# A change to a kernel

A Trainium2 kernel in Tile. Each change is traced through the code before it is run; then its result is given, and at the end why.

## The inputs

From the reference program:

~~~python
D_MODEL = 1024
BATCH = 1
SEQ = 2048
DEPTH = 1
GRID_W = 64
CTX_LEN = 256
N_MIXERS = 2
N_A_LAYERS = (DEPTH + N_MIXERS - 1) // N_MIXERS
N_B_LAYERS = DEPTH // N_MIXERS
EPS = 1e-6
HG_EXPAND = 128
HG_HEADS = D_MODEL // HG_EXPAND
HG_DK = HG_EXPAND
HG_DV = D_MODEL // HG_HEADS
HG_F = HG_HEADS * HG_DK
CHUNK = 64
D_RNN = D_MODEL
LRU_BLOCKS = 4
LRU_BW = D_RNN // LRU_BLOCKS
LRU_CONV_W = 4
LRU_C = 8.0
D_FF = 2816
FFN_CONV_W = 3
kernel_name = "hybrid_hgrn2_rglru_convffn_prefix_dit"
_drawn_inputs = setup_inputs
def setup_inputs(seed: int = 0) -> dict:
    key = jax.random.key(seed)
    ks = iter(jax.random.split(key, 32))
    nrm = lambda shape, s: jax.random.normal(next(ks), shape, jnp.float32) * s
    D = D_MODEL
    a0 = jax.random.uniform(next(ks), (N_B_LAYERS, 2, D_RNN), jnp.float32, 0.9, 0.999)
    sig = a0 ** (1.0 / LRU_C)
    lam = jnp.log(sig) - jnp.log1p(-sig)
    return {
        "x": nrm((BATCH, SEQ, D), 1.0),
        "c": nrm((BATCH, D), 1.0),
        "ctx": nrm((BATCH, CTX_LEN, D), 1.0),
        "c_ctx": nrm((D,), 1.0),
        "w_ada": nrm((DEPTH, D, 6 * D), D ** -0.5),
        "b_ada": nrm((DEPTH, 6 * D), 0.02),
        "norm_g": 1.0 + nrm((DEPTH, 2, D), 0.02),
        "hg_w_in": nrm((N_A_LAYERS, D, 5 * D), D ** -0.5),
        "hg_lb_logits": nrm((N_A_LAYERS + 1, 2, HG_F), 0.1),
        "hg_gnorm": 1.0 + nrm((N_A_LAYERS, HG_DV), 0.02),
        "hg_w_out": nrm((N_A_LAYERS, D, D), D ** -0.5),
        "lru_w_in": nrm((N_B_LAYERS, D, 2 * D_RNN), D ** -0.5),
        "lru_conv_w": nrm((N_B_LAYERS, LRU_CONV_W, D_RNN), LRU_CONV_W ** -0.5),
        "lru_conv_b": nrm((N_B_LAYERS, D_RNN), 0.02),
        "lru_wa": nrm((N_B_LAYERS, 2, LRU_BLOCKS, LRU_BW, LRU_BW), LRU_BW ** -0.5),
        "lru_ba": nrm((N_B_LAYERS, 2, D_RNN), 0.02),
        "lru_wx": nrm((N_B_LAYERS, 2, LRU_BLOCKS, LRU_BW, LRU_BW), LRU_BW ** -0.5),
        "lru_bx": nrm((N_B_LAYERS, 2, D_RNN), 0.02),
        "lru_lambda": lam,
        "lru_w_out": nrm((N_B_LAYERS, D_RNN, D), D_RNN ** -0.5),
        "ffn_w_up": nrm((DEPTH, D, 2 * D_FF), D ** -0.5),
        "ffn_conv_w": nrm((DEPTH, FFN_CONV_W, 2 * D_FF), FFN_CONV_W ** -0.5),
        "ffn_conv_b": nrm((DEPTH, 2 * D_FF), 0.02),
        "ffn_w_down": nrm((DEPTH, D_FF, D), D_FF ** -0.5),
        "final_g": 1.0 + nrm((D,), 0.02),
    }
def setup_inputs(seed=0):
    import zlib
    import numpy as np
    out = dict(_drawn_inputs(seed))
    spreads = {}
    factors = {'ctx': 8.0,
     'c_ctx': 6.804,
     'norm_g': 3.368,
     'hg_lb_logits': 8.0,
     'hg_gnorm': 4.748,
     'ffn_conv_b': 5.261,
     'final_g': 2.82}
    for name, (base, spread) in spreads.items():
        noise = np.random.default_rng([zlib.crc32(name.encode()), seed]).standard_normal(out[name].shape)
        drawn = base * np.exp(spread * noise) if base else spread * noise
        out[name] = __import__('jax').numpy.asarray(drawn.astype(out[name].dtype))
    for name, factor in factors.items():
        out[name] = (out[name] * factor).astype(out[name].dtype)
    return out
~~~

## The kernel

This version passes the check below. Parts that the changes do not touch are left out, as marked.

~~~python
import heapq
import numpy as np
from contextlib import ExitStack, contextmanager
import concourse.bass as bass
import concourse.tile as tile
import concourse.bacc as bacc
from concourse import mybir
from concourse.bass_utils import run_bass_kernel_spmd
F32 = mybir.dt.float32
F32R = mybir.dt.float32r
BF16 = mybir.dt.bfloat16
U32 = mybir.dt.uint32
AF = mybir.ActivationFunctionType
OP = mybir.AluOpType
AX = mybir.AxisListType
PSUM = bass.MemoryType.PSUM
DRAM = bass.MemoryType.DRAM
D = 1024
T = 2048
TC = 256
NH = 8
KT = 8
# ... lines 23 to 26 left out
HALF = T // 2
HT = NT // 2
# ... lines 29 to 32 left out
UT = 4
NS = 4 * UT
SEG = 33
def body(ctx, tc, a, out):
    nc = tc.nc
    pe, act, dve, pool, sp = nc.tensor, nc.scalar, nc.vector, nc.gpsimd, nc.sync
    cst = ctx.enter_context(tc.tile_pool(name="cst", bufs=1))
    dr = ctx.enter_context(tc.tile_pool(name="dr", bufs=1, space=DRAM))
# ... lines 41 to 51 left out
    def small(name, shape=(128, 8), dt=F32):
        return cst.tile(list(shape), dt, name=name)
# ... lines 54 to 59 left out
    def split(h, l, src):
        i = act.activation(h, src, AF.Copy)
        j = dve.tensor_tensor(l, src, h.bitcast(F32), OP.subtract)
        return i.ins, j.ins
    @contextmanager
    def behind_of(pair):
        with tc.issue_after(pair[0]), tc.issue_after(pair[1]):
            yield
# ... lines 68 to 73 left out
    def pool_(stack, name, bufs=1, **kw):
# ... lines 75 to 81 left out
        squared.append(act.activation(junk, xt, AF.Square, accum_out=ss).ins)
# ... lines 83 to 90 left out
    def normalize(xt, junk, stp, after=()):
# ... lines 92 to 136 left out
    cv_d = [dr.tile([128, 2, 2, 128], F32, name=f"cv{i}") for i in range(NH // 2)]
# ... lines 138 to 140 left out
    w_d = [[dr.tile([128, 2 * D], F32, name=f"w{h}{ty}") for ty in (1, 2)] for h in range(NH)]
# ... lines 142 to 149 left out
    def ticking():
        clock, agenda, asked = [0], [], []
        def at(when, f):
            heapq.heappush(agenda, (when, len(asked), f))
            asked.append(when)
# ... lines 155 to 157 left out
        def tick():
            clock[0] += 1
            run(clock[0])
        return clock, at, run, tick
    class Blocks:
        def __init__(self, ring, eng=pool):
            self.ring, self.w, self.eng = ring, {}, eng
# ... lines 165 to 168 left out
        def sums(self, eng, s1, s2):
# ... lines 170 to 172 left out
            self.src.update(S1=s1, S2=s2)
# ... lines 174 to 181 left out
        def split(self, n, w=None):
            if n in self.w:
                return
            if n == "S3" and n not in self.src:
                self.sum3(self.eng)
            if n == "S4" and n not in self.src:
                self.sum4("S2", self.eng)
            if w is None:
                w = self.ring()
            self.w[n] = w
            return split(w[:, 0], w[:, 1], self.src[n])
# ... lines 193 to 198 left out
    def early():
# ... lines 200 to 209 left out
        clock, at, run, tick = ticking()
        def ring():
# ... lines 212 to 218 left out
        def half_tile(tag, bufs, name=None):
            return pb.tile([128, UT, 128], F32, name=name or tag, tag=tag, bufs=bufs)
        def flat(x):
            return x.rearrange("p a b -> p (a b)")
# ... lines 223 to 232 left out
        def turn_tok(tp, ts, ks):
            for i, k in enumerate(ks):
                for j, t in enumerate(ts):
                    pe.transpose(tp[:, i, j], staged[t][:, k * 128:(k + 1) * 128], ident)
        silv = sil.rearrange("p (two k) -> p k two", two=2)
        silp = flat(half_tile("out", 4, "silp"))[:, 0:KT * 32].rearrange("p (k n) -> p k n", k=KT)
# ... lines 239 to 247 left out
        vb = [Blocks(ring) for _ in range(4)]
        def raw_v(p):
            raw = []
            for i in range(2):
# ... lines 252 to 255 left out
                sp.dma_start(r, a["w_in"][2 * p + i, 3])
# ... lines 257 to 286 left out
        with tc.issue_after(squared[-1]):
            made = vb[0].split("A11")
        m2 = flat(half_tile("out", 4, "m2"))
# ... lines 290 to 306 left out
        def split_ctx(g):
            b = cxt[:, g // 2, :, :, 2 * (g % 2):2 * (g % 2) + 2]
            return split(b[:, :, 0], b[:, :, 1], hmc[g].rearrange("p k s n -> p s k n"))
        made = evict_ctx(0)
        for f, g in ((evict_ctx, 1), (split_ctx, 0), (evict_ctx, 2), (split_ctx, 1),
                     (vb[0].split, "A12"), (evict_ctx, 3), (split_ctx, 2), (split_ctx, 3)):
# ... lines 313 to 326 left out
        def w_aside(p):
            for i, n in enumerate(("A21", "A22")):
                then(vb[p].split, n, aside[:, 2 * (p == 1) + i])
        def w_main(p):
            for n in ("A11", "A12"):
                if n not in vb[p].w:
                    then(vb[p].split, n, aside[:, 2 + (n == "A12")] if p == 3 else None)
# ... lines 334 to 337 left out
        def unit0(k):
# ... lines 339 to 343 left out
            return split(b[:, :, 0], b[:, :, 1], hm)
        hm1 = {}
        def unit1(k):
# ... lines 347 to 350 left out
            if k >= 4:
                b = block(1, 1)[:, :, :, k % 4]
                return split(b[:, :, 0], b[:, :, 1], hm)
            b = lp.tile([128, UT, 2, 128], F32R, name="stg", tag="stg", bufs=1)
            made = split(b[:, :, 0], b[:, :, 1], hm)
# ... lines 356 to 368 left out
        def put_split(n, j, src):
            split(rhs[n][:, :, 0, j], rhs[n][:, :, 1, j], src)
        def context_row(p, i, z):
            for kh, n in enumerate(("A21", "A22") if i else ("A11", "A12")):
                w = vb[p].w[n]
                for k in range(4):
                    h, l = [cxt[:, kh, :, x, k] for x in range(2)]
                    first, last = kh == k == 0, kh == 1 and k == 3
                    pe.matmul(z, w[:, 0, k], h, start=first, stop=False, skip_group_check=True)
# ... lines 378 to 380 left out
        def turned_out(o, dst, after=8):
# ... lines 382 to 387 left out
            at(clock[0] + after, turn)
# ... lines 389 to 395 left out
        for k in range(KT):
            at(clock[0] + 38 + 4 * k, lambda k=k: then(unit0, k))
        for p in range(4):
# ... lines 399 to 405 left out
            if p == 2:
                at(clock[0] + 4, lambda: norms(range(HT + UT, HT + UT + 2)))
                at(clock[0] + 14, lambda: norms(range(HT + UT + 2, NT)))
# ... lines 409 to 414 left out
        c0 = clock[0]
# ... lines 416 to 423 left out
        def finished(g, p, i, u, o, z=None):
            h, t0 = p.h + i, HT * g + UT * u
            if p.ty != 3:
                act.activation(o, o if z is None else z, AF.Silu)
                sp.dma_start(stashed(t0, UT, 3, h) if p.ty else q_d[h][t0 // UT], o)
            else:
                if z is not None:
                    act.activation(o, z, AF.Copy)
                turned_out(o, v_d[h][t0 // UT])
# ... lines 433 to 459 left out
        def raw_tiles(x):
            if not x:
                return [p.tile([128, 2, 4, 128], F32, name="raw", tag=tag, bufs=2 if p is rawp else 1)
# ... lines 463 to 466 left out
        def load_raws(pairs, x):
            tiles = raw_tiles(x) if isinstance(x, bool) else [raw_tiles(True)[i] for i in x]
            for p in pairs:
                p.raws([tiles.pop(0) for _ in range(2)])
                for i, r in enumerate(p.raw):
                    sp.dma_start(r.rearrange("p i k n -> p (i k n)"), a["w_in"][p.h + i, p.ty])
        class Heads(Blocks):
            def __init__(self, ty, h, eng):
                super().__init__(ring, eng)
                self.ty, self.h, self.z, self.summed = ty, h, {}, False
            def first_half(self, tile):
                sp.dma_start(tile, a["w_in"][self.h, self.ty])
                self.src = dict(zip(("A11", "A12"), (tile.rearrange("p (i k n) -> p i k n", i=2, k=4)[:, i]
                                                     for i in range(2))))
            def prepare(self, n):
# ... lines 482 to 486 left out
                self.split(LEFT[n])
        todo = []
        vs = [Heads(3, 2 * i, dve) for i in range(4)]
        for p, b in zip(vs, vb):
            p.w.update({n: b.w[n] for n in ("A11", "A12")})
# ... lines 492 to 495 left out
        for i in (0, 2):
            todo += [(1, p, n) for n in ("B11", "B21") for p in vs[i:i + 2]]
        todo += [(1, p, n) for n in ("B11", "B21") for p in gs[0:2]]
        todo.append((1, gs[2], "B11"))
        loads = {len(todo) - 5: (vs[0:2], False)}
        todo += [(1, p, n) for n in FACTORS[2:] for p in vs[0:2]]
        todo.insert(-9, (1, gs[2], "B21"))
        loads[len(todo) - 11] = [gs[2]], (0, 1)
        loads[len(todo) - 10] = [vs[2]], (2, 3)
        todo += [(1, gs[2], n) for n in FACTORS[2:]]
        loads[len(todo) - 4] = [vs[3]], (0, 1)
        todo += [(1, p, n) for n in FACTORS[2:] for p in vs[2:4]]
        loads[len(todo) - 6] = gs[0:2], False
        todo += [(1, p, n) for n in FACTORS[2:] for p in gs[0:2]]
        qs = [Heads(0, h, dve) for h in range(0, NH, 2)]
        loads[len(todo) - 9] = qs[0:2], True
        todo += [(1, p, n) for n in FACTORS for p in qs[0:2]]
        loads[len(todo) - 12] = qs[2:4], False
        todo += [(1, p, n) for n in FACTORS for p in qs[2:4]]
        turn_over = len(todo)
        for i, (ty, h) in enumerate(((3, 0), (3, 4), (4, 0), (4, 4), (0, 0), (0, 4))):
            both = [Heads(ty, h, pool), Heads(ty, h + 2, pool)]
            loads[len(todo) - 12] = both, i % 2 == 0
            todo += [(0, p, n) for n in FACTORS for p in both]
        last_use = {}
        for i, (g, p, n) in enumerate(todo):
# ... lines 522 to 538 left out
        def side_tokens(j, now):
# ... lines 540 to 549 left out
            def load():
                for u in range(2):
                    t = UT * u + j
                    sp.dma_start(xs[u], a["x"][t * 128:(t + 1) * 128])
# ... lines 554 to 570 left out
            load()
            at(now, norm)
            for i, (u, g) in enumerate(((0, 0), (0, 1), (1, 0), (1, 1))):
# ... lines 574 to 578 left out
        spare = []
        def spare_raw():
            if not spare:
                spare.extend([hq.tile([128, 4, D], F32, name="spare", tag="cxt", bufs=1), 0])
            spare[1] += 1
            return spare[0][:, (spare[1] - 1) % 4]
        def ada_rest():
            def load(n):
                i, k = divmod(n, KT)
                raw = spare_raw()
                sp.dma_start(raw, a["w_ada"][k * 128:(k + 1) * 128, (2 + i) * D:(3 + i) * D])
                return raw
            ahead = [load(n) for n in range(2)]
            yield
            for i in range(4):
                acc_ = lp.tile([128, D], F32, name="acc", tag="stg", bufs=1)
                for k in range(KT):
                    raw = ahead.pop(0)
                    s_ = sil[:, k:k + 1]
                    if k:
                        dve.scalar_tensor_tensor(acc_, raw, s_, acc_, OP.mult, OP.add)
                    else:
                        dve.tensor_scalar(acc_, raw, s_, None, OP.mult)
                    if k == KT - 1:
                        row = spare_raw()[:, 0:256]
                    if KT * i + k + 2 < 4 * KT:
                        ahead.append(load(KT * i + k + 2))
                    yield
                z = ps.tile([128, 256], F32, name="z", tag="tr")
                for n in range(4):
                    pe.matmul(z[32 * n:32 * n + 8], ones, acc_[:, n * 256:(n + 1) * 256],
                              start=True, stop=True, skip_group_check=True)
                for n in range(4):
# ... lines 612 to 618 stand in the diff
                factor_raw.extend([hq.tile([128, 2, UT, 4, 128], F32, name="fraw", tag="cxt", bufs=1), 0])
            raw = factor_raw[0][:, factor_raw[1] % 2]
            factor_raw[1] += 1
            i, kh = [(i, p.index(n)) for i, p in enumerate(PARTS) if n in p][0]
            sp.dma_start(raw, part_d[i][:, :, 4 * kh:4 * kh + 4])
            f = into()
            for j in range(UT):
                at(clock[0] + 9 + j, lambda j=j: split(f[:, j, 0], f[:, j, 1], raw[:, j]))
            return f
        def next_factor(n):
            rhs[n] = load_factor(n, lambda: factor_tile(n))
        LOOK = 4
        ready = 0
        for i, (g, p, n) in enumerate(todo):
            if i == 4:
                for kk in PLAIN:
                    if PLAIN[kk] != "B12":
                        rhs[PLAIN[kk]] = block(*kk)
# ... lines 637 to 644 stand in the diff
                g_, p_, n_ = todo[ready]
                p_.prepare(n_)
                ready += 1
            product(g, p, n)
            if last_use[g, n] == i:
                if g == 0 and n == "T2":
                    for _ in rest:
                        pass
                    factor_raw.clear()
                if g == 1:
                    next_factor(n)
                elif n == "T2":
                    tok.clear()
                    tok.update({kk: rhs[m] for kk, m in PLAIN.items() if m in rhs})
                    load_factor("B12", lambda: block(1, 0))
        run(1 << 30)
        ce.close()
        l0, l1 = vec[:, V_LB:V_LB + 16], vec[:, V_LB + 16:V_LB + 32]
# ... lines 663 to 672 left out
        dve.reciprocal(mx, mx)
# ... lines 674 to 687 left out
    def heads_core(kq, o_, t, oi_tile, small_tile, between=(), urgent=False):
        between = list(between)
# ... lines 690 to 697 left out
        for hs, oi in zip(q4s, ois):
# ... lines 699 to 709 left out
        for hs, oi in zip(q4s, ois):
# ... lines 711 to 718 left out
        scaled = dve.tensor_tensor(o, o, rs[:, 0:4, None].to_broadcast([128, 4, 128]), OP.mult).ins
        if urgent:
            with tc.issue_after(scaled):
# ... lines 722 to 725 left out
    def heads_turn(o_, g_, gh, gl, tp_tile):
        for hs in q4s:
# ... lines 728 to 731 left out
            last_split.append(split(gh[:, hs], gl[:, hs], tp))
    first_out = []
    early()
    clock, at, run, tick = ticking()
# ... lines 736 to 740 left out
    fix = pool_(c1, "fix")
    gp = pool_(c1, "gp", 2)
    xp = pool_(c1, "xp")
    def mixer_scan():
# ... lines 745 to 750 left out
                               compare_op=OP.is_ge, fill=0.0, base=blk - 1, channel_multiplier=-1)
        mf, mb = [fix.tile([128, 1, 128], F32, name=n) for n in ("mf", "mb")]
        for m, s in ((mf, 1), (mb, -1)):
            pool.memset(m, 1.0)
            q = m[:, 0].rearrange("p (a b) -> p a b", b=32)
            in_block(m[:, 0].rearrange("p (a c) -> p a c", a=2), 64)
            pool.affine_select(out=q, in_=q, pattern=[[32 * s, 4], [s, 32]],
                               compare_op=OP.is_ge, fill=0.0, base=0, channel_multiplier=-s)
        for i in range(2):
            pool.memset(mb[64 * i:64 * i + 64, 0, 64 - 64 * i:128 - 64 * i], 1.0)
        masks = [m.bitcast(U32).to_broadcast([128, UT, 128]) for m in (mb, mf)]
        scs = [ps.tile([128, UT, 128], F32, name=f"sc{d}", tag=f"sc{d}", bufs=1)
               for d in range(2)]
        for sc in scs:
            dve.memset(sc, 0.0)
        d1 = fix.tile([128, NS, SEG], BF16, name="d1")
        pool.memset(d1, 0.0)
        pool.memset(d1[:, :, 0:1], 1.0)
# ... lines 769 to 777 stand in the diff
            h, l = r[:, :, 0, k % 4], r[:, :, 1, k % 4]
            pe.matmul(z, w[:, 0, k], h, start=k == 0, stop=False, skip_group_check=True)
            pe.matmul(z, w[:, 0, k], l, start=False, stop=False, skip_group_check=True)
            pe.matmul(z, w[:, 1, k], h, start=False, stop=k == KT - 1, skip_group_check=True)
            if ticks:
                tick()
        def acc(z, w, rs):
            for k in range(KT):
                step(z, w, rs[k // 4], k, z.shape[1] == UT or k % 2)
        def project(w, u):
            n = 2 if u is None else UT
            z = ps.tile([128, n, 128], F32, name="z", tag="pj", bufs=3)
            acc(z, w, [cxt[:, kh] if u is None else tok[u, kh] for kh in range(2)])
            return z
        passed = []
        def gates(d, h, u, z):
            ns = 8 if u is None else NS
            F = Fs[2 if u is None else u][:, d, 0:ns, 1:SEG]
            zv = z.rearrange("p j (c t) -> p (j c) t", t=32)
            act.activation(F, zv[:, :, 31::-1] if d else zv, AF.Sigmoid)
            j = (1 - d) * NH + h
# ... lines 799 to 805 stand in the diff
        def factors(h, u, t0, q, v):
            nt = 2 if u is None else UT
            ns = 4 * nt
            F = Fs[2 if u is None else u]
            S = gp.tile([128, 2, ns, SEG], F32, name="S", tag="S", bufs=1)
            flat = lambda x: x.rearrange("p c t -> p (c t)")
            for d in range(2):
                dve.tensor_tensor_scan(flat(S[:, d]), flat(F[:, d]), flat(d1[:, 0:ns]), 0.0,
                                       OP.mult, OP.max)
            def mid(name, shape=(2, NS, 32), bufs=2, tag=None):
                return gp.tile([128, *shape], F32, name=name, tag=tag or name, bufs=bufs)
            ke = mid("ke", (2, ns, 32))
            dve.tensor_tensor(ke[:, 0], S[:, 0, :, 0:32], S[:, 0, :, 1:SEG], OP.subtract)
# ... lines 819 to 825 stand in the diff
            pool.tensor_tensor(pre[:, :, :, 2], pre[:, :, :, 1], tot[:, :, :, 1], OP.mult)
            pool.tensor_tensor(pre[:, :, :, 3], pre[:, :, :, 2], tot[:, :, :, 2], OP.mult)
            pool.tensor_tensor(sd, pre[:, :, :, 3], tot[:, :, :, 3], OP.mult)
            pool.tensor_copy(suf[:, :, :, 2], tot[:, :, :, 3])
            pool.tensor_tensor(suf[:, :, :, 1], suf[:, :, :, 2], tot[:, :, :, 2], OP.mult)
            pool.tensor_tensor(suf[:, :, :, 0], suf[:, :, :, 1], tot[:, :, :, 1], OP.mult)
            TBf = TB.rearrange("p r s g -> p r (s g)")
            def scaled(dst, src, w):
                w = w[..., None].to_broadcast(list(w.shape) + [32])
# ... lines 835 to 879 stand in the diff
            tr = ps.tile([128, n, 2, 128], F32, name="tr", tag="tr")
            for i in range(n):
                for d in range(2):
                    pe.transpose(tr[:, i, d], kd[:, d, 4 * (s0 + i):4 * (s0 + i) + 4], ident)
            kt = gp.tile([128, 2, 2, 128], F32, name="kt", tag="kt", bufs=2)
            act.activation(kt[:, 0:n], tr, AF.Copy)
            return kt
        def values(src):
            v = gp.tile([128, src.shape[1], 128], F32, name="v", tag=f"v{src.shape[1]}", bufs=2)
            sp.dma_start(v, src)
            return v
        def context_state(h, kd, sd, v):
            kts = []
            def state():
                kv = ps.tile([128, 2, 2, 128], F32, name="kv", tag="kv")
                for s in range(2):
                    for d in range(2):
                        pe.matmul(kv[:, d, s], kts[0][:, s, d], v[:, s], start=True, stop=True)
                kb = gp.tile([128, 2, 128], F32, name="kb", tag="sk", bufs=2)
                act.activation(kb, kv[:, 0], AF.Copy)
                dve.tensor_copy(Sf[:, h], kv[:, 1, 0])
                dve.scalar_tensor_tensor(Sf[:, h], Sf[:, h], sd[:, 1, 1:2], kv[:, 1, 1],
                                         OP.mult, OP.add)
                dve.scalar_tensor_tensor(Sb[:, h], kb[:, 1], sd[:, 0, 0:1], kb[:, 0],
                                         OP.mult, OP.add)
            return lambda: kts.append(turned(kd, 0, 2)), state
        def f_state(h, t0):
            if t0 >= HT and h >= NH - 2:
                return tops[0][:, 4 * (NH - 1) + h - NH + 2]
            return Sf[:, h]
        def unit_steps(h, t0, m):
            kts, states = [], []
            at_ = gp.tile([128, UT, 128], F32, name="at", tag="at", bufs=2)
            q_ = act if h == NH - 1 and t0 == NT - UT else sp
            def scores():
# ... lines 915 to 926 stand in the diff
                                else slice(j, j + 1)
                            score(d, s, ke[:, d, 4 * s + j], j,
                                  qp[:, d, 4 * s + qc.start:4 * s + qc.stop], qc)
                kts.append(turned(m["kd"], 2, 2))
                for d in range(2):
                    dve.copy_predicated(ABs[d], masks[d], scs[d])
                made_last.append(dve.tensor_tensor(at_, *ABs, OP.add).ins)
            def stepped(p):
                if p == 0:
                    states.append(gp.tile([128, UT - 1, 128], F32, name="states", tag="states",
                                          bufs=1))
                kt, sd, qi, v = kts[p], m["sd"], m["qi"], m["v"]
                late = is_late(h, t0 + 2 * p + 1)
                st = [f_state(h, t0)] + [states[0][:, i] for i in range(UT - 1)] + [f_state(h, t0)]
                kv = ps.tile([128, 2, 2, 128], F32, name="kv", tag="kv")
                for d in (1, 0):
                    for i in range(2):
                        pe.matmul(kv[:, d, i], kt[:, i, d], v[:, 2 * p + i], start=True, stop=True)
                for i in range(1 if late else 2):
                    s = 2 * p + i
                    dve.scalar_tensor_tensor(st[s + 1], st[s], sd[:, 1, s:s + 1], kv[:, 1, i],
                                             OP.mult, OP.add)
                sk = gp.tile([128, 2, 128], F32, name="sk", tag="sk", bufs=2)
# ... lines 950 to 953 left out
                q_.dma_start(stashed(t0 + s, n, 0, h), sk[:, 0:n])
                sp.dma_start(stashed(t0 + s, n, 1, h), qi[:, 0, 4 * s:4 * (s + n)].rearrange(
                    "p (j g) t -> p j (g t)", g=4))
            def outputs(p):
                st = [f_state(h, t0)] + [states[0][:, i] for i in range(UT - 1)]
                o = ps.tile([128, 2, 128], F32, name="o", tag="o")
                qi, v = m["qi"], m["v"]
                for i in range(2):
                    s = 2 * p + i
                    late = is_late(h, t0 + s)
                    pe.matmul(o[:, i], qi[:, 1, 4 * s:4 * s + 4], st[s], start=True, stop=False)
                    if late:
                        pe.matmul(o[:, i], qi[:, 0, 4 * s:4 * s + 4], Sb[:, h], start=False, stop=False)
# ... lines 967 to 970 left out
                so = gp.tile([128, 2, 128], F32, name="so", tag="so", bufs=2)
                act.activation(so[:, 0:n], o[:, 0:n], AF.Copy)
                q_.dma_start(stashed(t0 + 2 * p, n, 2, h), so[:, 0:n])
# ... lines 974 to 977 left out
        def keep_gate(h, t0, g):
            for i in range(UT):
                if is_late(h, t0 + i):
                    last_turn(g[:, i])
                else:
                    (act if h == NH - 1 and t0 >= HT else sp).dma_start(
                        stash[t0 + i][:, 3, h], g[:, i])
        made_last = []
        def tied(f):
            with tc.issue_after(made_last[-1]):
                return f()
        spare = []
        def spare_raw():
            if not spare:
                spare.extend([hq.tile([128, 4, D], F32, name="spare", tag="cxt", bufs=1), 0])
            spare[1] += 1
            return spare[0][:, (spare[1] - 1) % 4]
# ... lines 995 to 1009 left out
        def load_out_weight(k):
            if k < 4:
                p, tag = ((xp, "hm"), (xp, "xt"), (rawp, "raw"), (rawp, "raw"))[k]
                wraw[k] = p.tile([128, D], F32, name="wraw", tag=tag, bufs=1 if p is xp else 2)
# ... lines 1014 to 1017 left out
        def split_out_weight(k):
            split(w_out_part("h", k), w_out_part("l", k), wraw[k])
# ... lines 1020 to 1031 left out
        def top_outputs(hs):
            n, t = len(hs), NT - 1
            kv, qb, o, g = [top_part(i) for i in range(4)]
            ss, rs = [gp.tile([128, NH], F32, name=m, tag=m, bufs=2) for m in ("ss8", "rs8")]
            top_rs[hs] = rs
            oi = ps.tile([128, n, 128], F32, name="oi", tag="o")
            for j, h in enumerate(hs):
# ... lines 1039 to 1041 left out
            for j, h in enumerate(hs):
# ... lines 1043 to 1047 left out
        def top_scaled(hs):
            for j, h in enumerate(hs):
# ... lines 1050 to 1052 left out
        def top_turned(hs):
            r = slice(hs[0], hs[-1] + 1)
            tp = ps.tile([128, len(hs), 128], F32, name="tp", tag="tr")
            for j, h in enumerate(hs):
# ... lines 1057 to 1059 left out
            with tc.issue_after(passed[-1]):
                split(gls[0][:, r], gls[1][:, r], g)
        def last_out(o):
            h, t = NH - 1, NT - 1
            ss, rs = [gp.tile([128, NH], F32, name=m, tag=m, bufs=2) for m in ("ss8", "rs8")]
            y = gp.tile([128, 2, 128], F32, name="y15", tag="so", bufs=2)
            act.activation(y[:, 0], o, AF.Square, accum_out=ss[:, 0:1])
            rms_scale(rs[:, 0:1], ss[:, 0:1], 1, 128)
            act.activation(y[:, 1], o, AF.Copy, scale=rs[:, 0:1])
            dve.scalar_tensor_tensor(Sb[:, h], Sb[:, h], decb[:, h, t:t + 1], last_kv[0][:, 1],
                                     OP.mult, OP.add)
            def turn():
                tp = ps.tile([128, 128], F32, name="tp", tag="tr")
                pe.transpose(tp, y[:, 1], ident)
                last_o.append(tp)
            at(clock[0] + 5, turn)
        def last_turn(g):
            h, tp = NH - 1, last_o[0]
            dve.tensor_tensor(tp, tp, g, OP.mult)
            split(gls[0][:, h], gls[1][:, h], tp)
            first_out.append(tuple(gls))
        wts = {}
        def weight(g, h, ty):
# ... lines 1083 to 1096 stand in the diff
        order = [(g, h) for g in range(2) for h in range(NH)]
        def head(g, h):
            t0 = [HT * g, HT * g + UT]
            last = g == 1 and h == NH - 1
            def ctx_gates():
# ... lines 1102 to 1122 stand in the diff
            unit(0, (6, 11, 19, 21, 26, 30))
            n = order.index((g, h)) + 1
            ahead = [(*order[n], ty) for ty in (2, 1)] if n < len(order) else \
                [(g, hh, 4) for hh in (NH - 2, NH - 1)]
            for i, w in enumerate(ahead):
                at(clock[0] + 2 + 7 * i, lambda w=w: weight(*w))
            gate(1)
            unit(1, (6, 11, 19, 21, 24, 26) if last else (6, 11, 19, 21, 26, 30))
            if last:
                c = clock[0]
                for k in range(4):
                    at(c + 2 + k, lambda k=k: load_out_weight(k))
                for n, k in enumerate((4, 5, 6, 7)):
                    at(c + 8 + n, lambda k=k: load_out_weight(k))
                out_gate(NH - 2, 1)
                out_gate(NH - 2, 0)
                out_gate(NH - 1, 0)
                for k in range(4):
                    at(clock[0] + 1 + 2 * k, lambda k=k: split_out_weight(k))
                out_gate(NH - 1, 1)
        for g in range(2):
            for h in range(NH):
                c = clock[0]
# ... lines 1146 to 1154 left out
                if g == 1 and h == NH - 2:
                    at(c + 36, lambda: load_top(range(6)))
                    for i, hs in enumerate(((0, 1, 2, 3), (4, 5))):
# ... lines 1158 to 1184 left out
    RH = [128, HJ, 2, 4, 128]
    rhs_d = [{n: dr.tile(RH, F32, name=f"rhs{h}{n}") for n in RIGHT} for h in range(2)]
    NC = NFF // 2
# ... lines 1188 to 1208 left out
    def split_w(p, src, tag, bufs):
        w = p.tile([128, 2, 4, 128], F32R, name="w", tag=tag, bufs=bufs)
        split(w[:, 0], w[:, 1], src)
        return w
    fq = ctx.enter_context(ExitStack())
    qp = pool_(fq, "qp", side="right")
    PLACE_Q = {"T1": "ghl", "T2": "kq"}
    ghl2 = qp.tile([128, 2, 2, KT, 128], F32R, name="ghl", tag="ghl", bufs=1)
    ogs2 = qp.tile([128, 2, 2, NH, 128], F32, name="og", tag="og", bufs=1)
    kqs2 = qp.tile([128, 2, 2, NH, 128], F32, name="kq", tag="kq", bufs=1)
    raws = {}
    def raw_up(b):
        if not raws:
            raws["tile"] = qp.tile([128, 4, 2, 4, 128], F32, name="raw", tag="og", bufs=1)
# ... lines 1223 to 1227 left out
    def rhs_tile(n):
        if n in EARLY:
            return h2p.tile(RH, F32R, name=f"r{n}", tag=f"r{n}", bufs=1)
        if n in PLACE_Q:
            return qp.tile(RH, F32R, name=f"r{n}", tag=PLACE_Q[n], bufs=1)
# ... lines 1233 to 1244 left out
    class Pair(Blocks):
# ... lines 1246 to 1248 left out
        def load(self):
            self.raws([raw_up(b) for b in (self.c, NFF + self.c)])
    begun, behind = [], []
    first = [Pair(1, q) for q in range(2)]
    def mixer_out(c3):
# ... lines 1254 to 1296 left out
        def put(n, t, src):
            half, j = t // HT, t % HT // 2
            if half == 1 and n in EARLY:
                split(rhs[n][:, j, 0], rhs[n][:, j, 1], src)
# ... lines 1301 to 1309 left out
            put_split.append(split(w[:, 0], w[:, 1], src))
# ... lines 1311 to 1354 left out
        for t in range(NT - 1, -1, -1):
            lat = next_lat
            steps = ()
            if prev is not None:
# ... lines 1359 to 1377 left out
            if t == 1:
                load_rhs(1, "T2")
                for p in first:
                    p.load()
            if t == 0:
                for q, p in enumerate(first):
                    p.split("A11", hp.tile([128, 2, 4, 128], F32R, name="w", tag=("Sf", "Sb")[q],
# ... lines 1385 to 1392 left out
            if prev is not None and t:
# ... lines 1394 to 1402 left out
        last_put.append(hp.tile([128, 2, 4, 128], F32R, name="w", tag="Sb", bufs=1))
        for q, p in enumerate(first):
            p.split("A12", pl[0][:, q])
        for q, p in enumerate(first):
            p.sums(dve, *[pl[1][:, q, i].bitcast(F32) for i in range(2)])
        al = []
        for q, p in enumerate(first):
# ... lines 1410 to 1414 left out
        for q, p in enumerate(first):
            with tc.issue_after(kept) if q else ExitStack():
                p.split("S2", pl[0][:, 2 + q])
# ... lines 1418 to 1422 left out
        for q, p in enumerate(first):
            p.split("S1", None if q else p1)
        for q, p in enumerate(first):
# ... lines 1426 to 1430 left out
        for p in first:
            p.sum4("A12", dve)
        modulated2(0, *hms)
        with behind_of(put_split[-1]):
            for p in first:
# ... lines 1436 to 1438 left out
        for q, p in enumerate(first):
# ... lines 1440 to 1503 left out
    todo = []
    for half in (1, 0):
        for s in range(NFF // 2):
            pairs = [Pair(half, 2 * s + q) for q in range(2)]
            order = RIGHT
            if half == 1 and s == 0:
                pairs = first
                order = ("T1", "B22", "T3", "T4")
            todo += [(half, s, n, q, pairs) for n in order for q in range(2)]
# ... lines 1513 to 1520 left out
    def right_split(s, src):
        w = ring_tile([128, 2, 512])
        split(w[:, 0], w[:, 1], src)
        rights[s] = w[:, 0], w[:, 1]
    first_raw = []
    ring = {}
    def raw_down():
        if not ring:
            ring["tile"] = h2p.tile([128, 4, HALF], F32, name="rawd", tag="rB11", bufs=1)
            ring["n"] = 0
        ring["n"] += 1
        return ring["tile"][:, (ring["n"] - 1) % 4]
    def down_begin(i):
# ... lines 1534 to 1546 left out
        if 12 <= i:
            split(*lefts[i - 12], first_raw[i - 8])
# ... lines 1549 to 1552 left out
    for q, (u2, ug) in enumerate(begun):
        u2s[q], ugs[q] = u2, ug
    def prepare(g):
        if g >= len(todo):
            return
        half, s, n, q, pairs = todo[g]
        for p in pairs[:q + 1]:
            if id(p) not in loaded:
                loaded.add(id(p))
                p.load()
                p.sums(pool, *[wk.tile([128, 4, 128], F32, name=n, tag=n) for n in ("s1", "s2")])
        pairs[q].split(LEFT[n])
    loaded.update(id(p) for p in first)
    for n in ("T3", "T4"):
        load_rhs(1, n)
    with tc.high_priority(offset=tc.cur_priority - behind[0]), behind_of(behind[1]):
# ... lines 1569 to 1571 left out
    for g, (half, s, n, q, pairs) in enumerate(todo):
# ... lines 1573 to 1620 left out
        if g + 14 >= len(todo):
            down_begin(g + 14 - len(todo))
# ... lines 1623 to 1645 left out
    def load_left(s):
# ... lines 1647 to 1651 left out
        if ph == 1:
            return [a_block(1, 0, c, S[:, c].rearrange("p j n -> p (j n)")),
                    a_block(1, 1, c, left_raw())]
        if ph == 2:
            return [S[:, c].rearrange("p j n -> p (j n)"), a_block(0, 0, c, left_raw())]
# ... lines 1657 to 1659 left out
    def left_split(s, width, src, **kw):
# ... lines 1661 to 1666 left out
        made_left.append(split(h, l, src)[1])
    def make_left(s, raw):
# ... lines 1669 to 1673 left out
        if ph == 4:
            s4 = S[:, s % NC].rearrange("p j n -> p (j n)")
            dve.tensor_tensor(s4, raw[0], s4, OP.subtract)
    def load_right(s):
# ... lines 1678 to 1684 left out
        for i, blk in enumerate(blocks):
# ... lines 1686 to 1721 left out
    def finish(t, vs):
# ... lines 1723 to 1726 left out
        for i, v in enumerate(vs):
# ... lines 1728 to 1777 left out
    S = V = None
    for s in range(N):
        ph, c = divmod(s, NC)
        if s == 4:
# ... lines 1782 to 1785 left out
            S = wk.tile([128, NC, HT, 128], F32, name="S")
        if s == 4 * NC // 2:
            V = h2p.tile(ST, F32, name="V", tag="rB21", bufs=1)
# ... lines 1789 to 1830 left out
    def prepare_last(i):
        if i < len(pieces):
            j, cs = pieces[i]
            left_split(N + i, len(cs) * 128, S[:, cs.start:cs.stop, j], n=128)
    for i in range(2):
        prepare_last(i)
    for i, (j, cs) in enumerate(pieces):
# ... lines 1838 to 1841 left out
        for n, c in enumerate(cs):
# ... lines 1843 to 1848 left out
def layout(x, c, ctx, c_ctx, w_ada, b_ada, norm_g, hg_w_in, hg_lb_logits, hg_gnorm, hg_w_out,
# ... lines 1850 to 1855 left out
    w_in = f(hg_w_in)[0].reshape(KT, 128, 5, NH, 128).transpose(3, 2, 1, 0, 4).reshape(NH, 5, 128, D)
    w_up = f(ffn_w_up)[0].reshape(KT, 128, 2 * NFF, 128).transpose(2, 1, 0, 3).reshape(2 * NFF, 128, D)
    arrs = {"x": f(x)[0], "ctx": f(ctx)[0], "vecs": vecs, "conv": conv, "w_ada": f(w_ada)[0], "b_ada": f(b_ada),
            "w_in": w_in, "w_out": f(hg_w_out)[0], "w_up": w_up, "w_down": f(ffn_w_down)[0],
# ... lines 1860 to 1872 left out
~~~

## The check

Each version is built for the chip and then run in the instruction-level simulator with its race detector on. The run must end, and the outputs must be finite and agree with the reference within bounds. A version can fail by a data race, a semaphore race, a deadlock, NaN or inf, wrong values, a read of memory that it has not written, or a refusal by the build. The simulator fills memory that was never written with NaN and refuses most reads of bytes that still belong to an earlier tile. Tile gives a tile its slot at its first write; tiles of one tag take their slots in the order in which the code first writes them, while other ready work may be reordered; a deadlock over slots is found when the kernel is built.

## Change 1, to the kernel above

~~~diff
--- before.py
+++ after.py
@@ -612,7 +612,26 @@
                     act.activation(row[32 * n:32 * n + 8], z[32 * n:32 * n + 8], AF.Copy)
                 sp.dma_start(m_rows[i].rearrange("o (n c) -> (o n) c", n=4), row[0:128:32])
                 yield
-        rest = ada_rest()
+        def weights_rest():
+            todo = [(h, ty) for h in range(NH) for ty in (2, 1)]
+            ring = spare[0]
+            def load(n):
+                if n < len(todo):
+                    h, ty = todo[n]
+                    sp.dma_start(ring[:, n % 2], a["w_in"][h, ty])
+            load(0)
+            yield
+            hl = ring[:, 2:4]
+            for n, (h, ty) in enumerate(todo):
+                load(n + 1)
+                w = hl.bitcast(F32R)
+                split(w[:, 0], w[:, 1], ring[:, n % 2])
+                sp.dma_start(w_d[h][ty - 1], hl.rearrange("p i n -> p (i n)"))
+                yield
+        def all_rest():
+            yield from ada_rest()
+            yield from weights_rest()
+        rest = all_rest()
         factor_raw = []
         def load_factor(n, into):
             if not factor_raw:
@@ -637,8 +656,8 @@
             elif i == 0:
                 rhs["B11"], rhs["B21"] = block(0, 0), block(0, 1)
             if i == turn_over:
-                for m in range(37):
-                    at(clock[0] + 16 + 7 * m, lambda: next(rest, None))
+                for m in range(54):
+                    at(clock[0] + 16 + 5 * m + m // 4, lambda: next(rest, None))
             if i in loads:
                 load_raws(*loads[i])
             while ready < min(i + 1 + LOOK, len(todo)):
@@ -769,9 +788,12 @@
         Fs = [fix.tile([128, 2, n, SEG], F32, name=f"F{i}") for i, n in enumerate((NS, NS, 8))]
         ABs = [fix.tile([128, UT, 128], F32, name=f"AB{d}") for d in range(2)]
         TBs = [fix.tile([128, 4, n, 4], F32, name=f"TB{i}") for i, n in enumerate((UT, UT, 2))]
-        TXs = [fix.tile([128, 2, n, 4], F32, name=f"TX{i}") for i, n in enumerate((UT, UT, 2))]
-        for m in (*Fs, *TBs, *TXs):
+        TXs = [fix.tile([128, UT, 4], F32, name=f"TX{i}") for i in range(2)]
+        for m in (*Fs, *TBs):
             pool.memset(m, 1.0)
+        d2 = fix.tile([128, 2, NS, SEG], F32, name="d2")
+        pool.memset(d2, 0.0)
+        pool.memset(d2[:, :, :, 0:1], 1.0)
         for m in ABs:
             pool.memset(m, 0.0)
         def step(z, w, r, k, ticks=True):
@@ -799,7 +821,7 @@
             passed.append(act.activation(F, F, AF.Identity, bias=lb[:, j:j + 1],
                                          scale=oml[:, j:j + 1]).ins)
         def swish(z, tag):
-            x = gp.tile([128, UT, 128], F32, name=tag, tag=tag, bufs=2)
+            x = gp.tile([128, UT, 128], F32, name=tag, tag=tag, bufs=1)
             passed.append(act.activation(x, z, AF.Sigmoid).ins)
             dve.tensor_tensor(x, z, x, OP.mult)
             return x
@@ -819,7 +841,7 @@
             dve.tensor_tensor(ke[:, 1, :, 31::-1], S[:, 1, :, 0:32], S[:, 1, :, 1:SEG],
                               OP.subtract)
             tot = S[:, :, :, 32].rearrange("p d (s g) -> p d s g", g=4)
-            TB, TX = [x[2 if u is None else u] for x in (TBs, TXs)]
+            TB = TBs[2 if u is None else u]
             sd = mid("sd", (2, nt))
             pre, suf = TB[:, 0:4:2], TB[:, 1:4:2]
             pool.tensor_copy(pre[:, :, :, 1], tot[:, :, :, 0])
@@ -835,45 +857,49 @@
                 dve.tensor_tensor(dst, src, w, OP.mult)
             if u is None:
                 kd = mid("kd", (2, ns, 32), 1, "kdc")
-                scaled(kd, ke, TBf[:, 0:4:3])
-                return kd, sd
+                return kd, sd, lambda: scaled(kd, ke, TBf[:, 0:4:3])
+            TX = TXs[u]
             pool.tensor_copy(decb[:, h, t0:t0 + nt], sd[:, 0])
-            pool.tensor_copy(TX[:, 0, :, 0], tot[:, 0, :, 1])
-            pool.tensor_copy(TX[:, 0, :, 3], tot[:, 1, :, 2])
-            pool.tensor_copy(TX[:, 1, :, 0], tot[:, 1, :, 1])
-            pool.tensor_copy(TX[:, 1, :, 3], tot[:, 0, :, 2])
+            rt = mid("rt", (2, NS))
+            dve.reciprocal(rt, S[:, :, :, 32])
+            pool.tensor_copy(d2[:, 0, 2:NS:2, 0], rt[:, 0, 1:NS - 1:2])
+            pool.tensor_copy(d2[:, 1, 1:NS:2, 0], rt[:, 1, 0:NS:2])
+            pool.tensor_copy(TX[:, :, 1], tot[:, 1, :, 2])
+            pool.tensor_copy(TX[:, :, 2], tot[:, 0, :, 1])
+            pool.tensor_tensor(TX[:, :, 0], tot[:, 1, :, 1], tot[:, 1, :, 2], OP.mult)
+            pool.tensor_tensor(TX[:, :, 3], tot[:, 0, :, 1], tot[:, 0, :, 2], OP.mult)
             m = {"sd": sd, "ke": ke, "v": v}
             def suffix():
                 for d in range(2):
                     Fr = flat(F[:, d])[:, ::-1]
-                    dve.tensor_tensor_scan(Fr, Fr, flat(d1)[:, ::-1], 1.0, OP.mult, OP.max)
-                m["rt"] = mid("rt", (2, NS))
-                dve.reciprocal(m["rt"], S[:, :, :, 32])
+                    dve.tensor_tensor_scan(flat(S[:, d])[:, ::-1], Fr, flat(d2[:, d])[:, ::-1],
+                                           1.0 if d else rt[:, 0, NS - 1:NS], OP.mult, OP.max)
             def rest():
                 m["qp"] = qp = mid("qp")
                 qv = q.rearrange("p j (c t) -> p (j c) t", t=32)
-                dve.tensor_tensor(qp[:, 0], qv, F[:, 0, :, 1:SEG], OP.mult)
-                dve.tensor_tensor(qp[:, 1], qv, F[:, 1, :, 32:0:-1], OP.mult)
+                dve.tensor_tensor(qp[:, 0], qv, S[:, 0, :, 1:SEG], OP.mult)
+                dve.tensor_tensor(qp[:, 1], qv, S[:, 1, :, 32:0:-1], OP.mult)
                 def seg(x):
                     return x.rearrange("p (s g) t -> p s g t", g=4)
                 m["qi"] = qi = mid("qi")
-                scaled(qi, qp, TBf[:, 1:3])
-                qm, km = [mid(n, (UT, 4, 32), bufs=1) for n in ("qm", "km")]
-                m.update(qm=qm, km=km)
-                scaled(qm[:, :, 0:2], seg(qp[:, 0])[:, :, 0:2], TX[:, 0, :, 0:2])
-                scaled(qm[:, :, 2:4], seg(qp[:, 1])[:, :, 2:4], TX[:, 0, :, 2:4])
-                scaled(km[:, :, 0:2], seg(ke[:, 1])[:, :, 0:2], TX[:, 1, :, 0:2])
-                scaled(km[:, :, 2:4], seg(ke[:, 0])[:, :, 2:4], TX[:, 1, :, 2:4])
-                def halves(x, first):
-                    c = x[:, 0, first]
+                c = TBf[:, 1, 0]
+                dve.tensor_tensor(qi.rearrange("p d (s g) t -> p d s (g t)", g=2),
+                                  qp.rearrange("p d (s g) t -> p d s (g t)", g=2),
+                                  bass.AP(tensor=c.tensor, offset=c.offset,
+                                          ap=[list(c.ap[0]), [NS + 1, 2], [2, NS // 2], [0, 64]]),
+                                  OP.mult)
+                m["km"] = km = mid("km", (UT, 4, 32), bufs=1)
+                scaled(km[:, :, 0:2], seg(ke[:, 1])[:, :, 0:2], TX[:, :, 0:2])
+                scaled(km[:, :, 2:4], seg(ke[:, 0])[:, :, 2:4], TX[:, :, 2:4])
+                def halves(x):
+                    c = x[:, 0, 0]
                     step, inner = (32, [1, 32]) if len(x.shape) > 3 else (1, [0, 32])
                     return bass.AP(tensor=c.tensor, offset=c.offset,
-                                   ap=[list(c.ap[0]), [(NS + 1 - 2 * first) * step, 2],
+                                   ap=[list(c.ap[0]), [(NS + 1) * step, 2],
                                        [2 * step, NS // 2], inner])
-                dve.tensor_tensor(halves(qp, 1), halves(qp, 1), halves(m["rt"], 1), OP.mult)
                 m["kd"] = kd = mid("kd", bufs=1)
                 scaled(kd, ke, TBf[:, 0:4:3])
-                made_last.append(dve.tensor_tensor(halves(ke, 0), halves(ke, 0), halves(m["rt"], 0),
+                made_last.append(dve.tensor_tensor(halves(ke), halves(ke), halves(rt),
                                                    OP.mult).ins)
             return m, suffix, rest
         def turned(kd, s0, n):
@@ -915,12 +941,13 @@
                 def score(d, s, k, kc, q, qc):
                     pe.matmul(scs[d][32 * kc:32 * kc + 32, s, 32 * qc.start:32 * qc.stop], k, q,
                               start=True, stop=True, skip_group_check=True)
-                ke, qp, qm, km = [m[n] for n in ("ke", "qp", "qm", "km")]
+                ke, qp, km = [m[n] for n in ("ke", "qp", "km")]
                 kts.append(turned(m["kd"], 0, 2))
                 for s in range(UT):
                     for j in range(4):
                         qc = slice(2 - j // 2 * 2, 4 - j // 2 * 2)
-                        score(0, s, km[:, s, j], j, qm[:, s, qc], qc)
+                        score(0, s, km[:, s, j], j,
+                              qp[:, 1 - j // 2, 4 * s + qc.start:4 * s + qc.stop], qc)
                     for d in range(2):
                         for j in range(4):
                             qc = slice(j // 2 * 2, j // 2 * 2 + 2) if j % 2 == 1 - d \
@@ -1083,14 +1110,12 @@
             if (g, h, ty) not in wts:
                 wts[g, h, ty] = w = wp.tile([128, 2, KT, 128], F32R, name="w", tag="w")
                 flat = w.bitcast(F32).rearrange("p i k n -> p (i k n)")
-                if g and ty < 3:
+                if ty < 3:
                     sp.dma_start(flat, w_d[h][ty - 1])
                 else:
                     raw = rawp.tile([128, D], F32, name="raw", tag="raw")
                     sp.dma_start(raw, a["w_in"][h, ty])
                     split(w[:, 0], w[:, 1], raw.rearrange("p (k n) -> p k n", k=KT))
-                    if ty < 3:
-                        sp.dma_start(w_d[h][ty - 1], flat)
             return wts[g, h, ty]
         cxt = hq.tile([128, 2, 2, 2, 4, 128], F32R, name="cxt", tag="cxt", bufs=1)
         sp.dma_start(cxt.bitcast(F32), cxt_d)
@@ -1102,21 +1127,21 @@
                 for d in range(2):
                     gates(d, h, None, project(weight(g, h, 2 - d), None))
                 cv = values(cv_d[h // 2][:, h % 2])
-                context = factors(h, None, None, None, None)
-                for dt, f in zip((8, 17), context_state(h, *context, cv)):
+                kd, sd, keys = factors(h, None, None, None, None)
+                for dt, f in zip((5, 9, 12), (keys, *context_state(h, kd, sd, cv))):
                     at(clock[0] + dt, f)
             def gate(u):
                 for d in range(2):
                     gates(d, h, u, project(weight(g, h, 2 - d), u))
             def unit(u, after):
                 n = t0[u] // UT
-                q = gp.tile([128, UT, 128], F32, name="q", tag="q", bufs=2)
+                q = gp.tile([128, UT, 128], F32, name="q", tag="q", bufs=1)
                 sp.dma_start(q, q_d[h][n])
                 m, *parts = factors(h, u, t0[u], q, values(v_d[h][n]))
                 for f, dt in zip((*parts, *unit_steps(h, t0[u], m)), after):
                     at(clock[0] + dt, f)
             def out_gate(hh, u):
-                keep_gate(hh, t0[u], swish(project(weight(g, hh, 4), u), "q"))
+                keep_gate(hh, t0[u], swish(project(weight(g, hh, 4), u), ("q", "kdc")[hh % 2 ^ u]))
             if g == 0:
                 ctx_gates()
             gate(0)
~~~

### Trace

1. Hunks, in order.
 - `weights_rest`: splits all 16 type 1 and 2 weights in the `spare` tile (tag "cxt", 4 slots of D) and stores them to `w_d`. `rest` becomes `all_rest()`.
 - Timer: 54 calls in place of 37, at offset `16 + 5*m + m//4`.
 - `TXs` shrink to two `[128, UT, 4]` tiles without a memset; new `d2` is `[128,2,16,33]` F32.
 - `swish` and `q`: bufs 2 to 1.
 - `factors`: `rt` moves earlier, `d2` is filled, the suffix scan writes S instead of F, `qm` goes, `qi` gets a hand-built AP, and the context `kd` is deferred.
 - Scores read `qp`; `weight` reads `w_d` for g=0 too; context timers become 5, 9, 12; `out_gate` alternates tags "q" and "kdc".

2. Generator count. `ada_rest` yields 1 + 4*(8+1) = 37 times and `weights_rest` 1 + 16 = 17, together 54. Call 38 leaves `ada_rest`, evaluates `spare[0]` (filled by then) and loads weight (0,2). The last timer is at 16 + 265 + 13 = 294. If T2's last use in g=0 comes sooner, `for _ in rest` drains the generator before a new "fraw" takes the "cxt" slot. The start is unchanged: earlier `load_factor` splits end at +12, before +16.

3. Slots in `weights_rest`. n=0: load(1) into slot 1, split slot 0 into 2 and 3, DMA `hl` to `w_d[0][1]`. n=1: load(2) overwrites slot 0, read by the n=0 split; n=15: load(16) does nothing. All go through one tracked tile, so the reuse of slots 2:4 after the store is ordered too. Each `hl` half is `[128,1024]`, the layout of `[128,2,KT,128]` flattened. Every `w_d[h][ty-1]` is thus written once, before `weight` reads it.

4. Space. `d2` adds 2*16*33*4 = 4224 B. The TX tiles go from 128+128+64 = 320 to 128 B, so -192. `qm` gives back 2048 and one "q" buffer 2048. Net: 4224 - 192 - 4096 = -64 B. "kdc" holds 2*8*32 = 512 floats for the context and 4*128 = 512 for `swish`: equal.

5. Unwritten bytes? Columns 1, 2, 0 and 3 of `TX` are all written in each unit call before `rest` reads them. `d2` is fully memset. Context calls return before touching TX.

6. Suffix scan, d=0. In reverse, the state at column 0 of chunk c is max(1*state, d2[c,0]), and it seeds chunk c-1. `d2[:,0,2:NS:2,0]` has 7 entries and takes rt of chunks 1, 3 ... 13; the initial value is rt[15]. So odd chunks carry suffix*rt. At the end of chunk 1 the state is tot*rt, about 1, and max with 1.0 leaves rounding only; chunk 2 ends at tot ≤ 1 and yields to rt[1] ≥ 1. For d=1, `d2[:,1,1:NS:2,0]` takes rt[0,2..14] (8 entries), with initial 1.0 for chunk 15: even chunks carry rt. The removed `halves(qp, 1)` scaled just these: offset 1 with stride NS-1 gives d=0 odd, d=1 even. The initial `rt[:, 0, 15:16]` is a `[128,1]` fp32 pointer scalar at partition 0, like every operand; the Trainium skill on VectorE counts pointer scalars among the quadrant-checked inputs of `tensor_tensor_scan`, and here all agree.

7. `qi`. Base is row 1 element 0 of TBf; stride NS+1 = 17 reaches row 2 element 1. For d=0 both chunks of a pair use suf[2i]: the even one is direct, the odd one gives qp/tot[2i+1]*suf[2i] = qp*suf[2i+1]. For d=1 both use pre[2i+1]: the even one gives qp/tot[2i]*pre[2i+1] = qp*pre[2i]. Shapes are `[128,2,8,64]` on all three. Equal to the old weights.

8. Cross scores. Key 0, query 3 formerly carried tot1[1]*tot1[2], and key 1, query 2 carried 1. Now query 2 has 1/tot1[2], so keys need tot1[1]*tot1[2] and tot1[2]: TX columns 0 and 1. Keys 2 and 3 against queries 0 and 1 from d=0: query 1 has 1/tot0[1], so keys need tot0[1] and tot0[1]*tot0[2]: columns 2 and 3. Index `1 - j // 2` picks d=1 for j=0,1 and d=0 for j=2,3. `km` and `kd` are taken from `ke` before the in-place `halves(ke)` scaling.

9. Range. `rt` and the final `qp` have the old magnitudes. Smaller `km` values could flush terms, though likely only ones whose true product is negligible here.

10. Lifetime of S, bufs=1. The old last read was in `suffix` (+6); `rest` (+11) now reads it. Unit 0 to unit 1: `gate(1)` gives 2*8 = 16 ticks, so `rest` is traced first. Unit 1 to the next head in g=0: context projections tick on odd k only, 2*4 = 8, so unless hidden lines add ticks, `factors(h, None...)` writes a new S at +8, before `rest` at +11. Is that a deadlock?

11. The new scan waits for release of the old S, whose accessors include the two `qp` multiplies. Those need q, the suffix results and a "qp" slot (bufs=2; the previous unit's is read at its +19, which is +3 here). None needs the context S, `ke`, `sd` or TBs[2], and no printed `issue_after` puts `rest` behind context work. The scan is merely not ready; ready DVE work may be placed ahead of it. So there is no cycle, only a stall. No old data is overwritten early, since the slot passes only after release.

12. Other lifetimes. `q` with one buffer: read at +11, next allocated at +16 or +24. `ke` with bufs=2: the third allocation is at +24, after scores at +19. `d2` is read at +6 and rewritten at +16 at the earliest. Context `kd` is written by `keys` at +5 and read at +9; kv follows at +12. Next `kdc` use is a full head later.

13. `out_gate` tags: (6,1) kdc, (6,0) q, (7,0) kdc, (7,1) q. The first "q" comes after unit 1's `rest` (+11), since one 8-tick projection precedes it and its own adds 8. Consumers are traced immediately in `keep_gate`.

14. Weighing. The algebra, indices, space and DRAM producers all agree. The riskiest new access is the read of S in `dve.tensor_tensor(qp[:, 0], qv, S[:, 0, :, 1:SEG], OP.mult)`, traced after a new S in g=0; its inputs depend on nothing from the context call, so the slot rule resolves it by reordering. The remaining doubt is a hidden ordering edge there. A pass is forecast.

Verdict before the run: it passes the check (chance of passing: 77 in 100).

### Result

The version passed the check.

## Why change 1 passed

A near version produced NaN or inf:

~~~text
NonfiniteError: S_5406 has 11 nonfinite elements, 2.1484375%
~~~

From that version to this one:

~~~diff
--- before.py
+++ after.py
@@ -873,11 +873,11 @@
                 for d in range(2):
                     Fr = flat(F[:, d])[:, ::-1]
-                    dve.tensor_tensor_scan(Fr, Fr, flat(d2[:, d])[:, ::-1],
+                    dve.tensor_tensor_scan(flat(S[:, d])[:, ::-1], Fr, flat(d2[:, d])[:, ::-1],
                                            1.0 if d else rt[:, 0, NS - 1:NS], OP.mult, OP.max)
             def rest():
                 m["qp"] = qp = mid("qp")
                 qv = q.rearrange("p j (c t) -> p (j c) t", t=32)
-                dve.tensor_tensor(qp[:, 0], qv, F[:, 0, :, 1:SEG], OP.mult)
-                dve.tensor_tensor(qp[:, 1], qv, F[:, 1, :, 32:0:-1], OP.mult)
+                dve.tensor_tensor(qp[:, 0], qv, S[:, 0, :, 1:SEG], OP.mult)
+                dve.tensor_tensor(qp[:, 1], qv, S[:, 1, :, 32:0:-1], OP.mult)
                 def seg(x):
                     return x.rearrange("p (s g) t -> p s g t", g=4)
~~~

The easiest break was the 1.0 in column 0 of every chunk of `F`. The code memsets `Fs` to 1.0 once, and `gates` rewrites only columns `1:SEG`, so the boundary must survive every head.

The old in-place reverse scan was harmless. With `d1` and initial 1.0, column 0 got max(1*state, 1) = 1 again, since the products do not exceed 1. The new scan takes `d2`, whose column 0 holds reciprocals of chunk totals, values of 1 or more.

Written back into `F`, as in the near version, these replace the 1.0. On the next use of that `F`, the forward scan into `S` multiplies its state by the stale reciprocal at the boundary. The stored factor enters the next reverse scan too, so it can compound across heads until it overflows. The message's `S_5406 has 11 nonfinite elements` fits. It gives only the name `S`, which the printed code uses for the tile in `factors` and for a later one in `wk`, so the tile, head and instruction are not shown; that the bad values arise through `F` rests on the diff, whose lines change only the scan's output and the `qp` reads that go with it.

The line that protects this version is `dve.tensor_tensor_scan(flat(S[:, d])[:, ::-1], Fr, flat(d2[:, d])[:, ::-1],`. It only reads `F`, and `S` is wholly rewritten by the next forward scan. The `qp` multiplies read `S` to match. `ke`, `rt` and every read through `tot`, which is a view of `S`, come before the scans in `suffix` overwrite it. This rule comes from the code.

On a chip. No chip run of this version is shown, and a pass in the simulator leaves that open.

The trace in hindsight. The forecast was right. Steps 6 to 8 decided the arithmetic, and their counts hold on recounting: 7 and 8 reciprocals, stride 17 for `qi`, four `TX` columns.

Step 6 used "max(1*state, d2[c,0])" without asking what keeps that 1 in `F` from head to head. That is the real risk, so the cause was reached only in part. Step 14 named the right `S` read, but for its slot lifetime.

Steps 10, 11 and 14 left open the late read of `S` with one buffer and unseen ordering edges. The pass settles that the build finds no deadlock there, though not whether hidden ticks or reordering resolve it. Step 9 on magnitudes rested on judgement and is settled only for the test's inputs.

To carry over. When an in-place scan gets new seed values, check whether its output covers constants set once outside the loop, such as a boundary column of 1.0, and whether the new seeds still write the same constant back.
